# A change to a kernel

A Trainium2 kernel in raw Bass. Each change is traced through the code before it is run; then its result is given, and at the end why.

## The inputs

From the reference program:

~~~python
D_MODEL = 1024
BATCH = 1
SEQ = 256
DEPTH = 2
N_MIXERS = 2
N_CONV_LAYERS = (DEPTH + 1) // 2
N_MLA_LAYERS = DEPTH // 2
N_DENSE_LAYERS = (DEPTH + 1) // 2
N_MOE_LAYERS = DEPTH // 2
CONV_WIDTH = 3
N_HEADS = 8
QK_NOPE_DIM = 128
QK_ROPE_DIM = 64
QK_HEAD_DIM = QK_NOPE_DIM + QK_ROPE_DIM
V_HEAD_DIM = 128
Q_LORA_RANK = 384
KV_LORA_RANK = 256
ROPE_THETA = 10000.0
Q_BLOCK = 128
D_FF_DENSE = 2816
N_EXPERTS = 8
TOP_K = 2
D_FF_EXPERT = 2048
EPS = 1e-6
DEPTH_2 = 1
HEAD_DIM = 64
A_Q_HEADS = 8
A_KV_HEADS = 2
A_GROUP = A_Q_HEADS // A_KV_HEADS
B_HEADS = 4
B_V_DIM = 2 * HEAD_DIM
A_Q = A_Q_HEADS * HEAD_DIM
A_KV = A_KV_HEADS * HEAD_DIM
B_QK = B_HEADS * 2 * HEAD_DIM
B_V = B_HEADS * B_V_DIM
MIX_WIDTH = A_Q + B_V
IN_WIDTH = A_Q + 2 * A_KV + 2 * B_QK + B_V
D_FF = 4 * D_MODEL
GRID_W = 64
REL_BUCKETS = 32
REL_MAX_DIST = 128
_drawn_inputs = setup_inputs
def setup_inputs(seed=0):
    out = dict(first_inputs(seed))
    for name, value in second_inputs(seed + 1).items():
        if name != "x":
            out[name + "_2"] = value
    return out
def setup_inputs(seed=0):
    import zlib
    import numpy as np
    out = dict(_drawn_inputs(seed))
    spreads = {}
    factors = {'mla_q_a_norm': 8.0,
     'mla_kv_a_norm': 5.695,
     'mla_q_norm': 8.0,
     'mla_k_norm': 7.214,
     'a_q_norm_g_2': 8.0,
     'a_k_norm_g_2': 8.0,
     'b_k_norm_g_2': 10.461,
     'lambda_q1_2': 8.717,
     'lambda_k2_2': 24.414,
     'b_q_norm_g_2': 2.696,
     'b_subln_g_2': 5.709,
     'mlp_norm_g_2': 2.717}
    for name, (base, spread) in spreads.items():
        noise = np.random.default_rng([zlib.crc32(name.encode()), seed]).standard_normal(out[name].shape)
        drawn = base * np.exp(spread * noise) if base else spread * noise
        out[name] = __import__('jax').numpy.asarray(drawn.astype(out[name].dtype))
    for name, factor in factors.items():
        out[name] = (out[name] * factor).astype(out[name].dtype)
    return out
~~~

## The kernel

This version passes the check below. Parts that the changes do not touch are left out, as marked.

~~~python
from contextlib import ExitStack
import numpy as np
import concourse.bass as bass
from concourse import mybir
F32 = mybir.dt.float32
F32R = mybir.dt.float32r
I32 = mybir.dt.int32
U32 = mybir.dt.uint32
ALU = mybir.AluOpType
ACT = mybir.ActivationFunctionType
AX = mybir.AxisListType
P = 128
# ... lines 13 to 18 left out
WIDE = 512
# ... lines 20 to 22 left out
NH = 8
# ... lines 24 to 42 left out
U_UQ = U_DOWN + 6
# ... lines 44 to 50 left out
R0, KA, QA0, VA, KB, QB0, VB = (U_UQ + n for n in (0, 2, 3, 5, 6, 7, 9))
# ... lines 52 to 59 left out
for _name, _n in (("mix0", 8), ("ffn0", 8), ("mix1", 8), ("ffn1", 8), ("attn2", 8), ("mlp2", 8), ("qa", 3), ("kva", 2),
                  ("qn", 1), ("kn", 1), ("conv", 24), ("bq", 1), ("bk", 1), ("sub", 1), ("router", 64)):
# ... lines 62 to 83 left out
def build(nc, x_in, pos_in, weights, cols_in, rows_in, fixed_in, onehot_in, relb_in, out):
    ctx = ExitStack()
    with ctx:
# ... lines 87 to 105 left out
        hbuf = sb("hbuf", [P, NT, WIDE])
# ... lines 107 to 135 left out
        bank = [ctx.enter_context(nc.psum_tensor(f"bank{i}", [P, WIDE], F32)) for i in range(8)]
# ... lines 137 to 142 left out
        rel_rows = (act[:, 0, 3072:3584], act[:, 1, 3072:3584], hbuf[:, 0, :], hbuf[:, 1, :])
# ... lines 144 to 162 left out
        hi_done, lo_done, unit_used = sem("hi_done"), sem("lo_done"), sem("unit_used")
# ... lines 164 to 169 left out
        qn = act[:, :, 0:1024].rearrange("p t (h d) -> p t h d", h=NH)
        qr = act[:, :, 1024:1536].rearrange("p t (h d) -> p t h d", h=NH)
        kn = act[:, :, 1536:2560].rearrange("p t (h d) -> p t h d", h=NH)
# ... lines 173 to 297 left out
        def _(pe):
# ... lines 299 to 305 left out
            def product(c, i, ks, width, banks, k_first, k_last, slot=lambda k: k, nt=NT):
# ... lines 307 to 313 left out
                last.then_inc(unit_used, 1)
# ... lines 315 to 335 left out
            def ffn(tag, c0, nf, U, loops, width, nd, i0, f0=0, nt=NT, early=None, late=None, done=0, rows_ready=None,
# ... lines 337 to 346 left out
                def turn(fc, fv):
                    for t in range(nt):
                        pe.wait_ge(sem(tag + "_h"), done + nt * fc + t + 1 + fv * nt)
                        for j in range(nj):
                            last = nc.tensor.transpose(bank[2 + t][:, j * P:(j + 1) * P], hbuf[:, t, j * P:(j + 1) * P], ident)
# ... lines 352 to 357 left out
                def down_(c, i, fc, fv, first, final, within=None):
                    pe.wait_ge(sem(tag + "_hTl"), done + nt * fc + nt + fv * nt)
                    for j in range(nd):
# ... lines 361 to 364 left out
                        last.then_inc(unit_used, 1)
                        if within and j == 0:
                            within()
                def down_half(c, fc, n, final, within=None):
                    pe.wait_ge(sem(tag + "_hTl"), done + nt * fc + nt)
                    for j in range(nd):
# ... lines 371 to 375 left out
                        if n == 1:
                            last.then_inc(unit_used, 1)
                    if n == 0 and final:
                        last.then_inc(sem("down_n0"), 1)
                def down_first(c, fc):
                    pe.wait_ge(sem(tag + "_hTl"), done + nt * fc + nt)
                    for t in range(nt):
                        if t == 1:
                            pe.wait_ge(sem(tag + "_h"), done + 2 * nt)
                        for j in range(nd):
# ... lines 386 to 388 left out
                            if t == nt - 1:
                                last.then_inc(unit_used, 1)
# ... lines 391 to 427 left out
                else:
# ... lines 429 to 431 left out
                    for n in range(2):
                        for j in range(nd):
                            pe.wait_ge(lo_done, c + j + 1 + ROUND * i0)
                            last = down_step(c, i0, j, 0, n, False, j == nd - 1, late is None)
                            if n == 1:
                                last.then_inc(unit_used, 1)
# ... lines 438 to 477 left out
                second=lambda: turn_half("ffn0", 1, 6), last_turn=lambda: turn_half("mix1", 0, 0))
            chunk512(U_DOWN, 0, (bank[4], bank[6]), normed("mix1"), after={0: lambda: turn_half("mix1", 1, 2)})
            def turn_lora(k):
                for t in range(NT):
                    last = nc.tensor.transpose(bank[k // 2][:, (k % 2) * 256 + t * P:(k % 2) * 256 + (t + 1) * P],
                                               down[:, t, k * P:(k + 1) * P], ident)
                last.then_inc(sem("lora_T"), 1)
            product(U_DOWN + 4, 0, range(0, 4), 192, (bank[5], bank[7]), 0, KD - 1)
            pe.wait_ge(sem("down_c"), 2)
            for k in range(4):
                turn_lora(k)
            product(U_DOWN + 5, 0, range(4, 8), 192, (bank[5], bank[7]), 0, KD - 1)
            def q_chunk(c, banks):
                product(c, 0, (0, 1), WIDE, banks, 0, 2)
                product(c + 1, 0, (2,), WIDE, banks, 0, 2)
            def kv_chunk(c, banks):
                product(c, 0, (0, 1), WIDE, banks, 0, 1, slot=lambda k: 3 + k)
            def turn_four(o, src, at):
                for m in range(2):
                    for t in range(NT):
                        last = nc.tensor.transpose(o[:, m * 256 + t * P:m * 256 + (t + 1) * P],
                                                   src[:, t, at + m * P:at + (m + 1) * P], ident)
                last.then_inc(sem("qk_T"), 1)
            def turn_q_rope(half, o):
                pe.wait_ge(sem("qr_ready"), half + 1)
                turn_four(o, xn, half * 256)
            def turn_q(half, m, o):
                pe.wait_ge(sem("qn_c"), 2 * half + 2)
                turn_four(o, act, half * 512 + m * 256)
            def turn_k(half, m, o):
                pe.wait_ge(sem("k_ready"), half + 1)
                turn_four(o, act, 1536 + half * 512 + m * 256)
            def turn_k_rope(half, o):
                pe.wait_ge(sem("k_ready"), half + 1)
                turn_four(o, xn, 512 + half * 256)
            def scores(h):
                if h >= 2:
                    pe.wait_ge(sem("head_nm"), h - 1)
                r0 = (h % 2) * 64
                for qb, (a, n) in enumerate(((0, P), (P, 2 * P))):
                    o = bank[4 + h % 2][:, a:a + n]
                    mm(o, qnT[:, h, qb * P:(qb + 1) * P], knT[:, h, 0:n], start=True, stop=False)
                    last = mm(o, qrT[r0:r0 + 64, h // 2, qb * P:(qb + 1) * P], krT[r0:r0 + 64, h // 2, 0:n],
                              start=False, stop=True)
                last.then_inc(sem("head_S"), 1)
            def turn_p(h):
                pe.wait_ge(sem("head_p"), h + 1)
                if h >= 1:
                    pe.wait_ge(sem("head_pT"), h)
                for j in range(3):
                    last = nc.tensor.transpose(bank[6][:, j * P:(j + 1) * P], ebuf[:, h % 2, j * P:(j + 1) * P], ident)
                last.then_inc(sem("head_PT"), 1)
            def values(h):
                pe.wait_ge(sem("head_pT"), h + 1)
                if h >= 1:
                    pe.wait_ge(sem("head_ol"), h)
                a = (h % 2) * 256
                mm(bank[7][:, a:a + P], vn[:, 0, h, :], hbuf[:, h % 2, 0:P], start=True, stop=True)
                mm(bank[7][:, a + P:a + 256], vn[:, 0, h, :], hbuf[:, h % 2, P:256], start=True, stop=False)
                mm(bank[7][:, a + P:a + 256], vn[:, 1, h, :], hbuf[:, h % 2, 256:384], start=False, stop=True)\
                    .then_inc(sem("head_O"), 1)
            def wo(u, ks=(0, 1)):
                pair, n = WO_UNITS[u]
                pe.wait_ge(sem("head_ol"), 2 * pair + 2)
                pe.wait_ge(lo_done, U_WO + u + 1)
                for k in ks:
                    for t in range(NT):
                        h, l = xt(oslot(2 * pair + k), t)
                        last = mm3(bank[2 * n + t][:, :], h, l, (U_WO + u) % SPLIT, slice(k * WIDE, (k + 1) * WIDE),
                                   pair + k == 0, 2 * pair + k == KD - 1)
                if 1 in ks:
                    last.then_inc(unit_used, 1)
            pe.wait_ge(sem("lora_l"), 3)
            q_chunk(R0, (bank[4], bank[6]))
            pe.wait_ge(sem("down_c"), 4)
            turn_lora(4)
            pe.wait_ge(sem("lora_l"), 5)
            kv_chunk(KA, (bank[5], bank[7]))
            q_chunk(QA0, bank[0:2])
            kv_chunk(VA, bank[2:4])
# ... lines 558 to 570 stand in the diff
            scores(1)
            pe.wait_ge(sem("v_c"), 2)
            product(QB0, 0, (0, 1), WIDE, bank[2:4], 0, 2)
            turn_p(0)
            scores(2)
            values(0)
            product(QB0 + 1, 0, (2,), WIDE, bank[2:4], 0, 2)
            turn_p(1)
            scores(3)
            values(1)
            pe.wait_ge(sem("k_ready"), 2)
            kv_chunk(VB, bank[0:2])
            turn_p(2)
            pe.wait_ge(sem("qn_c"), 3)
            turn_q_rope(1, bank[2])
            turn_q(1, 0, bank[3])
            values(2)
            turn_p(3)
            pe.wait_ge(sem("v_c"), 4)
            turn_q(1, 1, bank[0])
            turn_k(1, 0, bank[1])
            values(3)
            pe.wait_ge(sem("qkT_a"), 4)
            turn_k(1, 1, bank[2])
            pe.wait_ge(sem("qkT_d"), 4)
            turn_k_rope(1, bank[3])
            pe.wait_ge(sem("qkT_a"), 6)
            pe.wait_ge(sem("qkT_d"), 6)
            scores(4)
            scores(5)
            wo(0)
            turn_p(4)
            scores(6)
            values(4)
            wo(1)
            turn_p(5)
            scores(7)
            values(5)
            wo(2)
            turn_p(6)
            wo(3)
            values(6)
            turn_p(7)
            wo(4)
            values(7)
            wo(6, (0,))
            wo(5)
            wo(6, (1,))
            turn_half("ffn1", 0, 4)
            wo(7)
            def route(ks):
                for k in ks:
                    for x_part in (xth, xtl):
                        last = mm(bank[0][0:2 * NE, 0:TOK], rw[:, k, :], x_part[:, k, :], start=(k == 0 and x_part is xth),
                                  stop=(k == KD - 1 and x_part is xtl))
                return last
            pe.wait_ge(sem("rt_l"), 1)
            pe.wait_ge(sem("norm_l"), KD * nth("ffn1") + 4)
            route(range(0, 4))
            turn_half("ffn1", 1, 6)
            pe.wait_ge(sem("norm_l"), KD * nth("ffn1") + KD)
            route(range(4, 8)).then_inc(sem("rt_L"), 1)
            fold = fixed[0:2 * NE, FIXED["fold"]:FIXED["fold"] + NE]
            pe.wait_ge(sem("rt_Lc"), 1)
            for t in range(NT):
                last = mm(bank[1][:, t * NE:(t + 1) * NE], ebuf[0:2 * NE, 0, t * P:(t + 1) * P], fold, start=True, stop=True)
            last.then_inc(sem("rt_S"), 1)
            before = fixed[:, FIXED["before"]:FIXED["before"] + P]
            pe.wait_ge(sem("chosen"), 1)
            mm(bank[2][:, 0:2 * NE].rearrange("p (t n) -> p t n", t=NT), before, chosen[:, :, 0:NE], start=True, stop=False)
            mm(bank[2][:, NE:2 * NE], ones, chosen[:, 0, 0:NE], start=False, stop=True).then_inc(sem("places"), 1)
            for t in range(NT):
                last = mm(bank[3][:, 0:NE], ones, chosen[:, t, 0:NE], start=(t == 0), stop=(t == NT - 1))
            last.then_inc(sem("counts"), 1)
            def gather(tag, source, lot, m):
                pe.wait_ge(sem(tag + "_sel"), lot)
                for k in range(KD):
                    for t in range(NT):
                        last = mm(bank[6 + k // 4][:, (k % 4) * P:(k % 4) * P + m], xn[:, t, k * P:(k + 1) * P],
                                  source[:, t, 0:m], start=(t == 0), stop=(t == NT - 1))
# ... lines 651 to 681 left out
            with pe.If(passes > 0):
# ... lines 683 to 687 left out
                with pe.Fori(0, passes) as v:
# ... lines 689 to 693 left out
                    for f in range(8):
# ... lines 695 to 700 left out
                        for j in range(2):
                            last = nc.tensor.transpose(bank[2][:, j * P:(j + 1) * P], hbuf[:, 0, j * P:(j + 1) * P], ident)
# ... lines 703 to 770 left out
            def turn_b(h):
# ... lines 772 to 778 left out
                for kb in range(2):
                    for qb in range(2):
                        last = nc.tensor.transpose(bank[6][:, kb * 256 + qb * P:kb * 256 + (qb + 1) * P],
                                                   hbuf[:, 0, qb * 256 + kb * P:qb * 256 + (kb + 1) * P], ident)
                last.then_inc(sem("b_PT"), 1)
            def values_b(h):
# ... lines 785 to 787 left out
                for qb in range(2):
                    for kb in range(2):
                        last = mm(bank[7][:, qb * P:(qb + 1) * P], hbuf[:, 1, kb * 256 + qb * P:kb * 256 + (qb + 1) * P],
# ... lines 791 to 800 left out
            def out2(u, ks=(0, 1)):
# ... lines 802 to 813 left out
                if 1 in ks:
                    last.then_inc(unit_used, 1)
# ... lines 816 to 888 left out
            def mlp_up(f, rows_ready=None, after=None, first=(3, 1)):
# ... lines 890 to 898 left out
                for u in range(4):
# ... lines 900 to 910 left out
                    last.then_inc(unit_used, 1)
                    if after and u == 0:
                        after()
            def mlp_down(f, ns):
# ... lines 915 to 917 left out
                for j in range(4):
# ... lines 919 to 924 left out
                    if 1 in ns:
                        last.then_inc(unit_used, 1)
# ... lines 927 to 939 left out
        def _(sc):
            A = nc.scalar.activation
            def split_hi(c, i):
                sc.wait_ge(raw_full[(c // 2) % RAW], 16 * (c // ROUND + 1) + 16 * i)
                if c >= SPLIT:
                    sc.wait_ge(unit_used, c - SPLIT + 1 + ROUND * i)
                n = WIDE if c in HALVED else UNIT
                A(wh[:, c % SPLIT, 0:n], raw[:, (c // 2) % RAW, (c % 2) * UNIT:(c % 2) * UNIT + n], ACT.Copy).then_inc(hi_done, 1)
            def follow(c, n, i):
                for u in range(c, c + n):
                    if u + SPLIT < TOTAL:
                        split_hi(u + SPLIT, i)
                    else:
                        sc.wait_ge(unit_used, u + 1 + ROUND * i)
            def followed(c, n, i, step):
                follow(c, n - 1, i)
                sc.wait_ge(unit_used, c + n + ROUND * i)
# ... lines 957 to 1079 left out
            conv_hi(1)
            out_proj(U_OUT, "ffn0")
            def leave_ff1(c, nd):
                squares("mix1", 0)
                turned_hi("mix1", 0, 0)
                follow(c, 2, 0)
                squares("mix1", 1)
                turned_hi("mix1", 1, 2)
            rs_ready("ffn0")
            ffn("ff", U_FF1, FF1 // FG, 2, 4, FG, 2, 0, leave=leave_ff1)
            follow(U_DOWN, 4, 0)
            rs_ready("mix1")
            for t in range(NT):
                A(down[:, t, 0:WIDE], bank[4 + 2 * t][:, :], ACT.Copy, scale=nrs[:, t:t + 1]).then_inc(sem("down_c"), 1)
            def lora_hi(k):
                sc.wait_ge(sem("lora_T"), 4 if k < 4 else 5)
                A(xth[:, k, :], bank[k // 2][:, (k % 2) * 256:(k % 2 + 1) * 256], ACT.Copy,
                  scale=col("qa", k) if k < 3 else col("kva", k - 3)).then_inc(sem("lora_hi"), 1)
            follow(U_DOWN + 4, 1, 0)
            for k in range(4):
                lora_hi(k)
            for t in range(NT):
                sc.wait_ge(sem("down_c"), t + 1)
                A(xn[:, t, 0:QR], down[:, t, 0:QR], ACT.Square, accum_out=ss[:, t:t + 1]).then_inc(sem("lora_ss"), 1)
            follow(U_DOWN + 5, 1, 0)
            for t in range(NT):
                A(down[:, t, WIDE:704], bank[5 + 2 * t][:, 0:192], ACT.Copy, scale=nrs[:, t:t + 1]).then_inc(sem("down_c"), 1)
            for t in range(NT):
                sc.wait_ge(sem("down_c"), 3 + t)
                A(xn[:, t, QR:QR + KVR], down[:, t, QR:QR + KVR], ACT.Square, accum_out=ss[:, NT + t:NT + t + 1])\
                    .then_inc(sem("lora_ss"), 1)
            lora_hi(4)
            def evac_q(half, banks):
                for t in range(NT):
                    A(act[:, t, 512 * half:512 * (half + 1)], banks[t][:, :], ACT.Copy).then_inc(sem("qn_c"), 1)
            def square_q(half):
                if half:
                    sc.wait_ge(sem("q_red"), 2)
                else:
                    sc.wait_ge(sem("kr_done"), 1)
                for t in range(NT):
                    sc.wait_ge(sem("qn_c"), 2 * half + t + 1)
                    A(qsq[:, t, :, :], qn[:, t, 4 * half:4 * half + 4, :], ACT.Square).then_inc(sem("q_sq"), 1)
            def square_k(half, banks):
                if half:
                    sc.wait_ge(sem("k_red"), 1)
                for t in range(NT):
                    A(ksq[:, t, :, :], banks[t][:, :].rearrange("p (h d) -> p h d", h=4), ACT.Square).then_inc(sem("k_sq"), 1)
            def evac_v(half, banks):
                sc.wait_ge(sem("lora_rs"), 1)
                for t in range(NT):
                    A(act[:, t, 2560 + 512 * half:2560 + 512 * (half + 1)], banks[t][:, :], ACT.Copy,
                      scale=rs[:, 50 + t:51 + t]).then_inc(sem("v_c"), 1)
            def evac_turned(lot, at, o, gain=None):
                sc.wait_ge(sem("qk_T"), lot)
                g = {"scale": col(gain)} if gain else {}
                A(wide[:, at:at + WIDE], o[:, :], ACT.Copy, **g).then_inc(sem("qkT_a"), 1)
            def exps(h):
                sc.wait_ge(sem("head_nm"), h + 1)
                b = h % 2
                for qb, (a, n) in enumerate(((0, P), (P, 2 * P))):
                    A(ebuf[:, b, a:a + n], ebuf[:, b, a:a + n], ACT.Exp, scale=-1.0, bias=stat[:, 2 * b + qb:2 * b + qb + 1],
                      accum_out=stat[:, 4 + 2 * b + qb:5 + 2 * b + qb]).then_inc(sem("head_e"), 1)
            def copy_p(h):
                sc.wait_ge(sem("head_PT"), h + 1)
                if h >= 2:
                    sc.wait_ge(sem("head_O"), h - 1)
                A(hbuf[:, h % 2, 0:384], bank[6][:, 0:384], ACT.Copy).then_inc(sem("head_pT"), 1)
            def out_hi(h):
                sc.wait_ge(sem("head_O"), h + 1)
                A(xth[:, oslot(h), :], bank[7][:, (h % 2) * 256:(h % 2 + 1) * 256], ACT.Copy).then_inc(sem("head_oh"), 1)
            follow(R0, 2, 0)
            for t in range(NT):
                A(act[:, t, 1024:1536], bank[4 + 2 * t][:, :], ACT.Copy).then_inc(sem("r_c"), 1)
            for t in range(NT):
                sc.wait_ge(sem("r_c"), t + 1)
                A(xn[:, t, 0:512], act[:, t, 1024:1536], ACT.Square).then_inc(sem("q_sq"), 1)
            follow(KA, 1, 0)
            square_k(0, (bank[5], bank[7]))
            follow(QA0, 2, 0)
# ... lines 1160 to 1169 stand in the diff
            exps(1)
            follow(QB0, 1, 0)
            copy_p(0)
            out_hi(0)
            exps(2)
            copy_p(1)
            follow(QB0 + 1, 1, 0)
            evac_q(1, bank[2:4])
            square_q(1)
            out_hi(1)
            exps(3)
            copy_p(2)
            evac_v(1, bank[0:2])
            evac_turned(7, 4608, bank[2])
            out_hi(2)
            copy_p(3)
            sc.wait_ge(sem("q_red"), 3)
            evac_turned(9, 1536, bank[0], "qn")
            out_hi(3)
            evac_turned(11, 3584, bank[2], "kn")
            follow(VB, 1, 0)
            exps(4)
            exps(5)
            follow(U_WO, 1, 0)
            copy_p(4)
            out_hi(4)
            exps(6)
            follow(U_WO + 1, 1, 0)
            copy_p(5)
            out_hi(5)
            exps(7)
            follow(U_WO + 2, 1, 0)
            copy_p(6)
            follow(U_WO + 3, 1, 0)
            out_hi(6)
            copy_p(7)
            out_hi(7)
            follow(U_WO + 4, 1, 0)
            A(rw[:, :, 0:NE], cols[:, COLS["router"]:COLS["router"] + 64].rearrange("p (k n) -> p k n", k=KD), ACT.Copy)\
                .then_inc(sem("rt_h"), 1)
            follow(U_WO + 5, 1, 0)
            squares("ffn1", 0)
            follow(U_WO + 6, 1, 0)
            turned_hi("ffn1", 0, 4)
            follow(U_WO + 7, 1, 0)
            squares("ffn1", 1)
            turned_hi("ffn1", 1, 6)
            rs_ready("ffn1")
            sc.wait_ge(sem("rt_L"), 1)
            A(ebuf[0:2 * NE, 0, 0:TOK], bank[0][0:2 * NE, 0:TOK], ACT.Copy).then_inc(sem("rt_Lc"), 1)
            A(xn[:, 1, :], x[:, 1, :], ACT.Copy, scale=nrs[:, 1:2]).then_inc(sem("norm_xn"), 1)
            sc.wait_ge(sem("rt_d"), 1)
            A(small[:, 64:66], small[:, 62:64], ACT.Exp).then_inc(sem("rt_e"), 1)
            def gathered(lot):
                for k in range(KD):
                    if k % 4 == 0:
                        sc.wait_ge(sem("moe_g"), lot * 2 + k // 4 + 1)
                    A(xth[:, k, 0:CAP], bank[6 + k // 4][:, (k % 4) * P:(k % 4) * P + CAP], ACT.Copy, scale=col("ffn1", k))\
                        .then_inc(sem("moe_gh"), 1)
            def turned_sel(e):
                sc.wait_ge(sem("moe_selT"), e + 1)
                A(selt[0:CAP, :], bank[5][0:CAP, 0:TOK], ACT.Copy).then_inc(sem("moe_selc"), 1)
            def outputs(e, n):
                if n == 0:
                    sc.wait_ge(sem("moe_y"), e + 1)
                else:
                    sc.wait_ge(unit_used, U_MOE + 48 + 48 * e)
                A(xth[0:CAP, 4 * n:4 * n + 4, P:TOK], bank[4 + n][0:CAP, :].rearrange("p (k n) -> p k n", k=4), ACT.Copy)\
                    .then_inc(sem("moe_yh"), 1)
            gathered(0)
            sc.wait_ge(sem("order"), 1)
            passes = sc.value_load(order[0:1, 8:9], min_val=0, max_val=MORE)
            def leave_moe(c, nd):
                outputs(NE - 1, 0)
                outputs(NE - 1, 1)
                follow(c, nd, 4 * NE - 4)
            def expert(e, loops, **ends):
                ffn("ff", U_MOE, FFE // FG, 2, loops, FG, 2, e * 4, e, nt=1, done=DONE_FF1, early=lambda: turned_sel(e), **ends)
            with sc.Fori(0, NE - 1) as e:
                expert(e, 3, late=(lambda: gathered(e + 1), lambda n: outputs(e, n)))
# ... lines 1250 to 1290 left out
            def evac_in2(n):
                c = (1, 0, 2, 3, 4)[n]
                w = WIDE if n < 4 else 256
                sc.wait_ge(unit_used, U_IN2 + min(4 * n + 4, 18))
# ... lines 1295 to 1334 left out
            def copy_b(h):
# ... lines 1336 to 1338 left out
                A(hbuf[:, 1, :], bank[6][:, :], ACT.Copy).then_inc(sem("b_pT"), 1)
# ... lines 1340 to 1423 left out
            def mlp_hi(f):
                sc.wait_ge(sem("ff_h"), DONE_MOE + f + 1)
                A(mlp_turned(f)[0][:, 0:4, :], hbuf[:, :, :].rearrange("p a (j n) -> p (a j) n", n=TOK), ACT.Copy)\
                    .then_inc(sem("ff_hTh"), 1)
            def mlp_cross(f):
                sc.wait_ge(unit_used, mlp_units(f)[0] + 4)
# ... lines 1430 to 1442 left out
        def _(dv):
# ... lines 1444 to 1458 left out
            def follow(c, n, i):
                for u in range(c, c + n):
                    if u + SPLIT < TOTAL:
                        split_lo(u + SPLIT, i)
                    else:
                        dv.wait_ge(unit_used, u + 1 + ROUND * i)
# ... lines 1465 to 1478 left out
            def out_proj(c0, tag):
                follow(c0, 3, 0)
                dv.wait_ge(unit_used, c0 + 4)
# ... lines 1482 to 1485 left out
                dv.wait_ge(unit_used, c0 + 8)
# ... lines 1487 to 1489 left out
            def ffn(tag, c0, nf, U, loops, width, nd, i0, f0=0, nt=NT, early=None, late=None, done=0, leave=None):
                nj = width // P
                ug = 4
                def evac(fc, fv, b=0):
                    for t in range(nt):
                        dv.wait_ge(sem(tag + "_e"), done + nt * fc + t + 1 + fv * nt)
                        if nd == 2:
                            step = sem(tag + "_s")
                            m = P if nt == NT else CAP
                            e, g, u, h = ebuf[0:m, t, 0:FG], bank[b + t][0:m, 0:FG], bank[b + t][0:m, FG:2 * FG], hbuf[0:m, t, 0:FG]
# ... lines 1500 to 1504 left out
                        else:
                            V.tensor_tensor(hbuf[:, t, :], ebuf[:, t, :], ebuf[:, t, :], ALU.mult).then_inc(sem(tag + "_h"), 1)
# ... lines 1507 to 1638 left out
            def leave_ff1(c, nd):
# ... lines 1640 to 1642 left out
                dv.wait_ge(unit_used, c + nd)
# ... lines 1644 to 1647 left out
            def leave_ff2(c):
                for n in range(2):
                    if n == 0:
                        dv.wait_ge(sem("down_n0"), 2)
                    else:
                        dv.wait_ge(unit_used, c + 4)
# ... lines 1654 to 1688 left out
            def rotate_q(half, buf):
                h0 = 4 * half
                dv.wait_ge(sem("r_c"), 2)
                tables = [trigq[:, n, :, None, :].to_broadcast((P, NT, 4, 32)) for n in range(4)]
                temps = [buf[:, n // 2, (n % 2) * 256:(n % 2 + 1) * 256].rearrange("p (t h d) -> p t h d", t=NT, h=4)
                         for n in range(4)]
                to = xn[:, :, 0:512].rearrange("p t (h d) -> p t h d", h=NH)
                rotate(to[:, :, h0:h0 + 4, 0:32], to[:, :, h0:h0 + 4, 32:64], qr[:, :, h0:h0 + 4, 0:32], qr[:, :, h0:h0 + 4, 32:64],
                       tables, temps)
                dv.sem_inc(sem("qr_ready"), 1)
            def low_scales():
                dv.wait_ge(sem("lora_rs"), 1)
                mark(V.tensor_scalar(low[:, 2:4], sst[:, 48:50], QH * EPS, None, ALU.mult))
                mark(V.tensor_scalar(low[:, 0:2], low[:, 0:2], 1.0 / QH, EPS, ALU.mult, ALU.add))
                for t in range(NT):
                    r = V.tensor_scalar(kr1[:, t, :], kr1[:, t, :], sst[:, 50 + t:51 + t], rs[:, 50 + t:51 + t], ALU.mult, ALU.mult)
                    link(r) if t else mark(r)
                link(V.tensor_tensor(low[:, 0:2], low[:, 0:2], sst[:, 50:52], ALU.mult))
            def k_sums(half):
                c = 16 + 8 * half
                dv.wait_ge(sem("k_sq"), 2 * half + 2)
                V.tensor_reduce(ss[:, c:c + 8].rearrange("p (t h) -> p t h", t=NT), ksq, AX.X, ALU.add).then_inc(sem("k_red"), 1)
                dv.wait_ge(sem("k_red"), half + 1)
                for t in range(NT):
                    V.tensor_scalar(sst[:, c + 4 * t:c + 4 * t + 4], ss[:, c + 4 * t:c + 4 * t + 4], 1.0 / QH, low[:, t:t + 1],
                                    ALU.mult, ALU.add).then_inc(sem("k_ms"), 1)
            def k_scaled(half, banks):
                dv.wait_ge(sem("k_rs"), half + 1)
                rk = rs[:, 16 + 8 * half:24 + 8 * half].rearrange("p (t h) -> p t h", t=NT)[:, :, :, None]
                for t in range(NT):
                    mark(V.tensor_tensor(kn[:, t, 4 * half:4 * half + 4, :], banks[t][:, :].rearrange("p (h d) -> p h d", h=4),
                                         rk[:, t, :, :].to_broadcast((P, 4, NOPE)), ALU.mult))
                to = xn[:, :, 512:1024].rearrange("p t (h d) -> p t h d", h=NH)[:, :, 4 * half:4 * half + 4, :]
                link(V.tensor_tensor(to, kr1[:, :, None, :].to_broadcast((P, NT, 4, 64)), rk.to_broadcast((P, NT, 4, 64)), ALU.mult))
                dv.sem_inc(sem("k_ready"), 1)
            def q_sums(half):
                c = 8 * half
                r = ss[:, 32:48].rearrange("p (t h) -> p t h", t=NT)[:, :, 4 * half:4 * half + 4]
                n = ss[:, 48 + c:56 + c].rearrange("p (t h) -> p t h", t=NT)
                dv.wait_ge(sem("q_sq"), 4 + 2 * half)
                V.tensor_reduce(n, qsq, AX.X, ALU.add).then_inc(sem("q_red"), 1)
                dv.wait_ge(sem("q_red"), half + 2)
                link(V.tensor_tensor(n, n, r, ALU.add))
                for t in range(NT):
                    V.tensor_scalar(sst[:, c + 4 * t:c + 4 * t + 4], ss[:, 48 + c + 4 * t:52 + c + 4 * t], low[:, 2 + t:3 + t], None,
                                    ALU.add).then_inc(sem("q_ms"), 1)
            def q_scales(half):
                dv.wait_ge(sem("q_rs"), half + 1)
                link(V.tensor_scalar(rs[:, 8 * half:8 * half + 8], rs[:, 8 * half:8 * half + 8], -1.0, None, ALU.mult))
            def evac_turned(lot, at, o, gain=None):
                dv.wait_ge(sem("qk_T"), lot)
                if gain:
                    V.tensor_scalar(wide[:, at:at + WIDE], o[:, :], col(gain), None, ALU.mult).then_inc(sem("qkT_d"), 1)
                else:
                    V.tensor_copy(wide[:, at:at + WIDE], o[:, :]).then_inc(sem("qkT_d"), 1)
            def row_max(h):
                b = h % 2
                dv.wait_ge(sem("head_S"), h + 1)
                if h >= 2:
                    dv.wait_ge(sem("head_PT"), h - 1)
                for qb, (a, n) in enumerate(((0, P), (P, 2 * P))):
                    c = 8 * (h // 4) + 4 * qb + h % 4
                    r = V.tensor_tensor_reduce(out=ebuf[:, b, a:a + n], in0=bank[4 + b][:, a:a + n], in1=maskt[:, a:a + n],
                                               scale=rs[:, c:c + 1], scalar=3.0e38, op0=ALU.add, op1=ALU.min,
                                               accum_out=stat[:, 2 * b + qb:2 * b + qb + 1])
                    if qb == 0:
                        mark(r)
                    else:
                        r.then_inc(sem("head_nm"), 1)
            def weigh(h):
                b = h % 2
                dv.wait_ge(sem("head_e"), 2 * h + 2)
                link(V.reciprocal(stat[:, 8:10], stat[:, 4 + 2 * b:6 + 2 * b]))
                mark(V.tensor_scalar(ebuf[:, b, 0:P], ebuf[:, b, 0:P], stat[:, 8:9], None, ALU.mult))
                V.tensor_scalar(ebuf[:, b, P:384], ebuf[:, b, P:384], stat[:, 9:10], None, ALU.mult).then_inc(sem("head_p"), 1)
                dv.wait_ge(sem("head_p"), h + 1)
            def out_lo(h):
                dv.wait_ge(sem("head_oh"), h + 1)
                V.tensor_tensor(xtl[:, oslot(h), :], bank[7][:, (h % 2) * 256:(h % 2 + 1) * 256], f32(xth[:, oslot(h), :]),
                                ALU.subtract).then_inc(sem("head_ol"), 1)
            follow(R0, 2, 0)
            low_scales()
# ... lines 1771 to 1782 stand in the diff
            row_max(1)
            weigh(0)
            weigh(1)
            follow(KA, 1, 0)
            k_scaled(1, bank[0:2])
            row_max(2)
            out_lo(0)
            follow(QA0, 1, 0)
            weigh(2)
            row_max(3)
            out_lo(1)
            q_sums(1)
            weigh(3)
            follow(QA0 + 1, 1, 0)
            q_scales(1)
            out_lo(2)
            evac_turned(8, 1024, bank[3], "qn")
            evac_turned(10, 3072, bank[1], "kn")
            out_lo(3)
            evac_turned(12, 5632, bank[3])
            follow(VA, 1, 0)
            row_max(4)
            row_max(5)
            weigh(4)
            weigh(5)
            follow(KB, 1, 0)
            follow(QB0, 1, 0)
            row_max(6)
            out_lo(4)
            follow(QB0 + 1, 1, 0)
            weigh(6)
            follow(VB, 1, 0)
            row_max(7)
            out_lo(5)
            follow(U_WO, 1, 0)
            weigh(7)
            follow(U_WO + 1, 2, 0)
            out_lo(6)
            follow(U_WO + 3, 1, 0)
            out_lo(7)
            follow(U_WO + 4, 1, 0)
            dv.wait_ge(sem("rt_h"), 1)
            V.tensor_tensor(rw[:, :, NE:2 * NE], cols[:, COLS["router"]:COLS["router"] + 64].rearrange("p (k n) -> p k n", k=KD),
                            f32(rw[:, :, 0:NE]), ALU.subtract).then_inc(sem("rt_l"), 1)
            link(V.memset(ones, 1.0))
            link(V.memset(gates[:, :, :], 0.0))
            link(V.memset(f32(selt[:, :]), 0.0))
            link(V.memset(chosen[:, :, :], 0.0))
            link(V.memset(place[:, :, :], 0.0))
            dv.wait_ge(unit_used, U_WO + 6)
            add_half(0, bank[0:2], ADDED["ffn1"])
            follow(U_WO + 5, 2, 0)
            turned_lo("ffn1", range(0, 4), 4)
            dv.wait_ge(unit_used, U_WO + 8)
            add_half(1, bank[2:4], ADDED["ffn1"])
            follow(U_WO + 7, 1, 0)
            turned_lo("ffn1", range(4, 8), 6)
            dv.wait_ge(sem("norm_rs"), nth("ffn1") + 1)
            V.tensor_scalar(xn[:, 0, :], x[:, 0, :], nrs[:, 0:1], None, ALU.mult)
            lg, top, fi, first, second = (small[:, 16 * n:16 * (n + 1)].rearrange("p (t n) -> p t n", t=NT) for n in (0, 1, 2, 5, 6))
            io = fixed[:, None, FIXED["iota"]:FIXED["iota"] + 8].to_broadcast((P, NT, NE))
            dv.wait_ge(sem("rt_S"), 1)
            link(V.tensor_tensor(lg, bank[1][:, 0:2 * NE].rearrange("p (t n) -> p t n", t=NT),
                                 nrs[:, 0:NT, None].to_broadcast((P, NT, NE)), ALU.mult))
            for t in range(NT):
                r = V.max(top[:, t, :], lg[:, t, :])
                link(r) if t else mark(r)
            for t in range(NT):
                r = V.max_index(topi[:, t, :], top[:, t, :], lg[:, t, :])
                link(r) if t else mark(r)
            link(V.tensor_copy(fi, topi[:, :, :]))
            mark(V.tensor_tensor(first, io, fi[:, :, 0:1].to_broadcast((P, NT, NE)), ALU.is_equal))
            link(V.tensor_tensor(second, io, fi[:, :, 1:2].to_broadcast((P, NT, NE)), ALU.is_equal))
            V.tensor_tensor(chosen[:, :, 0:NE], first, second, ALU.add).then_inc(sem("chosen"), 1)
            V.tensor_tensor(small[:, 62:64], top[:, :, 1], top[:, :, 0], ALU.subtract).then_inc(sem("rt_d"), 1)
            dv.wait_ge(sem("chosen"), 1)
            dv.wait_ge(sem("places"), 1)
            link(V.tensor_copy(place[:, :, 0:NE], bank[2][:, 0:2 * NE].rearrange("p (t n) -> p t n", t=NT)))
            slots = fixed[:, FIXED["slots"]:FIXED["slots"] + P]
            every = fixed[:, FIXED["every"]:FIXED["every"] + P]
# ... lines 1863 to 1936 left out
            with dv.If(passes > 0):
                dv.wait_ge(sem("moe_go"), 4 * NE - 4)
                with dv.Fori(0, passes) as v:
# ... lines 1940 to 1949 left out
                    for f in range(8):
                        g, u, h = bank[0][:, 0:FG], bank[0][:, FG:2 * FG], hbuf[:, 0, 0:FG]
# ... lines 1952 to 1999 left out
            def keys_a():
                k = act[:, :, 512:640].rearrange("p t (h d) -> p t h d", d=HD)
                sw = hbuf[:, 0, 0:256].rearrange("p (t h d) -> p t h d", t=NT, h=2)
# ... lines 2003 to 2059 left out
            def mix(h):
# ... lines 2061 to 2069 left out
                for qb in range(2):
                    e = act[:, h % 2, 2304 + qb * 256:2304 + (qb + 1) * 256]
                    f = act[:, h % 2, 2816 + qb * 256:2816 + (qb + 1) * 256]
                    r = V.scalar_tensor_tensor(out=hbuf[:, 0, qb * 256:(qb + 1) * 256], in0=f,
# ... lines 2074 to 2162 left out
            dv.wait_ge(unit_used, U_OUT2 + 6)
# ... lines 2164 to 2166 left out
            dv.wait_ge(unit_used, U_OUT2 + 8)
# ... lines 2168 to 2170 left out
            def mlp_h(f):
# ... lines 2172 to 2177 left out
                V.scalar_tensor_tensor(out=hbuf[:, :, :], in0=ebuf[:, :, :], scalar=0.0, in1=ebuf[:, :, :], op0=ALU.max,
                                       op1=ALU.mult).then_inc(sem("ff_h"), 1)
            def mlp_lo(f):
                hi, lo = mlp_turned(f)
                dv.wait_ge(sem("ff_hTh"), DONE_MOE + f + 1)
                V.tensor_tensor(lo[:, 0:4, :], hbuf[:, :, :].rearrange("p a (j n) -> p (a j) n", n=TOK), f32(hi[:, 0:4, :]),
# ... lines 2184 to 2195 left out
def weight_stream(w):
# ... lines 2197 to 2230 left out
    for c, m in ((KA, ukv[:, 0:4, :NOPE]), (VA, ukv[:, 0:4, NOPE:]), (KB, ukv[:, 4:8, :NOPE]), (VB, ukv[:, 4:8, NOPE:])):
# ... lines 2232 to 2299 left out
~~~

## The check

Each version is built for the chip and then run in the instruction-level simulator with its race detector on. The run must end, and the outputs must be finite and agree with the reference within bounds. A version can fail by a data race, a semaphore race, a deadlock, NaN or inf, wrong values, a read of memory that it has not written, or a refusal by the build. The simulator fills memory that was never written with NaN and refuses most reads of bytes that still belong to an earlier tile.

## Change 1, to the kernel above

~~~diff
--- before.py
+++ after.py
@@ -558,13 +558,13 @@
             pe.wait_ge(sem("r_c"), 2)
             turn_q_rope(0, bank[4])
             turn_q(0, 0, bank[6])
-            kv_chunk(KB, bank[0:2])
+            turn_k(0, 0, bank[5])
+            turn_k(0, 1, bank[7])
             pe.wait_ge(sem("qkT_a"), 1)
             turn_q(0, 1, bank[4])
-            turn_k(0, 0, bank[5])
-            turn_k(0, 1, bank[7])
             pe.wait_ge(sem("qkT_d"), 1)
             turn_k_rope(0, bank[6])
+            kv_chunk(KB, bank[0:2])
             pe.wait_ge(sem("qkT_a"), 3)
             pe.wait_ge(sem("qkT_d"), 3)
             scores(0)
@@ -1160,10 +1160,11 @@
             evac_q(0, bank[0:2])
             square_q(0)
             evac_turned(1, 4096, bank[4])
+            evac_turned(4, 2560, bank[7], "kn")
+            evac_turned(5, 512, bank[4], "qn")
             evac_v(0, bank[2:4])
             follow(VA, 1, 0)
-            evac_turned(3, 512, bank[4], "qn")
-            evac_turned(5, 2560, bank[7], "kn")
+            sc.wait_ge(unit_used, KB + 1)
             square_k(1, bank[0:2])
             follow(KB, 1, 0)
             exps(0)
@@ -1771,12 +1772,12 @@
             r_sums()
             k_sums(0)
             rotate_q(0, ebuf)
-            rotate_q(1, hbuf)
             k_scaled(0, (bank[5], bank[7]))
             evac_turned(2, 0, bank[6], "qn")
+            evac_turned(3, 2048, bank[5], "kn")
             q_sums(0)
-            evac_turned(4, 2048, bank[5], "kn")
             evac_turned(6, 5120, bank[6])
+            rotate_q(1, hbuf)
             q_scales(0)
             row_max(0)
             k_sums(1)
~~~

### Trace

1. The diff, hunk by hunk.
 - PE: `turn_k(0, 0, bank[5])` and `turn_k(0, 1, bank[7])` become `qk_T` lots 3 and 4. `turn_q(0, 1, bank[4])` becomes lot 5, and rope K stays lot 6. `kv_chunk(KB, bank[0:2])` moves behind lot 6.
 - ScalarE: lots 4 and 5 go to `wide` 2560 and 512, ahead of `evac_v(0)`. A wait `unit_used >= KB + 1` precedes `square_k(1)`.
 - VectorE: lot 3 goes to `wide` 2048, ahead of `q_sums(0)`. `rotate_q(1, hbuf)` moves behind lot 6.

2. Do the lot numbers match the data? PE issues rope Q (1), Q heads 0-1 (2), K heads 0-1 (3), K heads 2-3 (4), Q heads 2-3 (5), rope K (6). The evacuations are:
 - ScalarE: 1 from bank 4 to 4096, 4 from bank 7 to 2560 with "kn", 5 from bank 4 to 512 with "qn".
 - VectorE: 2 from bank 6 to 0 with "qn", 3 from bank 5 to 2048 with "kn", 6 from bank 6 to 5120.

 Each head pair takes 512 columns, so every bank, gain and destination agrees.

3. Are the reused banks free?
 - Banks 5 and 7 held KA. `square_k(0)` feeds `k_sq`, `k_sums(0)` and `k_rs`, and `k_scaled(0)` then raises `k_ready`. `turn_k` waits for `k_ready >= 1`, which follows both readers.
 - Bank 4: lot 5 waits `qkT_a >= 1`, the evacuation of lot 1.
 - Bank 6: lot 6 waits `qkT_d >= 1`, the evacuation of lot 2.
 - Banks 0 and 1: KB overwrites QA0, whose only printed reader is `evac_q(0)`. `turn_q(0, ...)` has waited `qn_c >= 2` earlier on PE, which closes it.

4. Do the two waits of 3 before `scores(0)` still cover everything? `qkT_a` = 3 means lots 1, 4, 5; `qkT_d` = 3 means lots 2, 3, 6. All operands of heads 0-3 are then written. Scores write banks 4 and 5 (lots 5 and 3 out), `turn_p(0)` bank 6 (lot 6 out) and `values(0)` bank 7 (lot 4 out). Each counter is incremented here by a single engine, so no different increment meets these waits.

5. Can ScalarE read KB too early? `evac_turned(5, ...)` used to prove KB done because KB preceded that transpose. Now it does not. The added `sc.wait_ge(unit_used, KB + 1)` replaces it: `product` ends with `last.then_inc(unit_used, 1)`, and units run R0, R0+1, KA, QA0, QA0+1, VA, KB. The increment is on the matmul, and the Trainium skill says engine-attached updates fire on completion, so it is a sound guard. VectorE's `k_scaled(1)` comes behind `k_sq` and `k_rs`.

6. Is there a cycle? PE lots 3 and 4 need `k_scaled(0)`, which precedes every evacuation on VectorE. `square_q(0)` precedes ScalarE's lot 1, so `q_sums(0)` gets `q_sq` 4 without lots 4 or 5. KB needs its high and low halves, but no VectorE `follow` stood or stands between `follow(R0, 2, 0)` and `weigh(1)`, and the preceding ScalarE follows are the same. `follow(VA, 1, 0)` needs only VA, issued before the turns. VectorE's `row_max(0)` then gets `head_S` after KB and the evacuations. No cycle appears.

7. Is late `rotate_q(1, hbuf)` safe? It writes `xn` columns 256-511. `turn_q_rope(0)` reads 0-255, `k_scaled(0)` writes 512-1023, and lot 6 reads from 512. Its reader, `turn_q_rope(1)`, waits `qr_ready >= 2`. Its input, `act` 1024:1536, is not overwritten by `evac_q(1)` at 512:1024. `hbuf` is next written by `copy_p(0)`, behind `weigh(0)`, later on VectorE and chained through `head_p` and `head_PT`.

8. Can `square_k(1)` collide with that scratch? Before, lot 5 was a `turn_k` behind `k_ready`, hence behind `rotate_q(1)`. Now nothing orders the two, which matters only if `ksq` lies in `hbuf`; its definition is left out. For `qsq`, `sc.wait_ge(sem("q_red"), 3)` before writing `wide` 1536 hints at storage in the later half of `qnT`. A matching place for `ksq` at 3072:4096 would fit, since lots 10 and 11 come behind `k_ready` 2. That is a hint, not proof. `ksq` cannot be `ebuf`, because `row_max(0)` writes it before `k_sums(1)`. No printed line makes it `hbuf`.

9. Does early `evac_turned(3, 2048, ...)` damage `qsq` before `q_sums(0)`? `square_q(1)` later refills `qsq` while head 3 still uses its part of 2048:3072, so `qsq` cannot lie there in a working kernel.

10. Forecast: the printed orderings close and a pass is expected. The riskiest new access is `square_k(1, bank[0:2])`, closed on the PSUM side by `sc.wait_ge(unit_used, KB + 1)`. The remaining doubt is a race on unseen `ksq` storage.

Verdict before the run: it passes the check (chance of passing: 77 in 100).

### Result

The version passed the check. It also gave the right result on a Trainium2 chip.

## Why change 1 passed

A near version failed with a data race:

~~~text
PsumBankConflict: PSUM bank conflict (core 0): Activation READ(bank0) and the earlier PE WRITE(bank0) both use PSUM bank 0, partitions 0-31, and nothing orders them: the earlier instruction is PE instruction #1507 and engine Activation is only synchronized with PE instructions through #1494.
Prior Instruction I-1484 :  PE Matmult out=[dt.float32@bank0_set:[[512, 128], [1, 512]]] in=[dt.float32r@wh_set+2560:[[6144, 128], [1, 512]], dt.float32r@xt2_set+3072:[[4096, 128], [1, 128]]] start_tensor_calc=False stop_tensor_calc=True tile_size=(128, 128) tile_position=(0, 0) 
[cut]
~~~

From that version to this one:

~~~diff
--- before.py
+++ after.py
@@ -1165,4 +1165,5 @@
             evac_v(0, bank[2:4])
             follow(VA, 1, 0)
+            sc.wait_ge(unit_used, KB + 1)
             square_k(1, bank[0:2])
             follow(KB, 1, 0)
~~~

`square_k(1, bank[0:2])` reads banks 0 and 1, which `kv_chunk(KB, bank[0:2])` fills. The code needs a wait that cannot be met before KB's completion. In the kernel before the change, ScalarE's lot 5 came from a transpose queued behind KB, so waiting for that lot also covered KB. The change issues KB after lot 6, and ScalarE waits only for lots 1, 4 and 5. `follow(VA, 1, 0)` reaches no further than `VA + 1`, and `k_red` covers only the first half.

The near version lacks `sc.wait_ge(unit_used, KB + 1)`. Its message has Activation reading bank 0 after PE #1507's write, while synchronized only through #1494. The reader is likely `square_k(1)` and #1507 a KB matmul; the message prints no Activation instruction. The gap fits: four rope-K transposes after #1494, then KB, with #1507 its ninth matmul if each `mm3` makes three.

The added line closes this. `product` ends with `last.then_inc(unit_used, 1)`, and KB is the unit that raises the count to `KB + 1`. The Trainium skill says an increment attached to an engine instruction fires on completion, matmuls complete in program order, and engines must be kept apart by bank and quadrant.

The trace in hindsight. The forecast was right. Step 5 decided it: it saw that lot 5 no longer proves KB finished and named the replacing wait. One detail of step 7 is false: `k_scaled(0)` writes only heads 0-3 of the `xn` range 512:1024, which is columns 512-767, not 512-1023. Its conclusion stands, since columns 256-511 are still untouched by it. Recounted, `qkT_a` 3 is lots 1, 4, 5 and `qkT_d` 3 is lots 2, 3, 6; `q_sq` 4 is two plus two.

Step 8 left open where `ksq` lies, and its placement at 3072:4096 was a guess, as its own words say. The clean race-detector run settles that doubt as far as the simulated program goes: `square_k(1)` and the late `rotate_q(1, hbuf)` did not conflict. It does not show where `ksq` lies.

To carry over. When a matmul group is moved behind transposes on the PE queue, check each reader of its banks on other engines for a wait that cannot be met before that group's completion, since a wait on an earlier transpose no longer covers it.
